# A change to a kernel

A Trainium2 kernel in raw Bass. Each change is traced through the code before it is run; then its result is given, and at the end why.

## The inputs

From the reference program:

~~~python
D_MODEL = 1024
BATCH = 1
SEQ = 512
DEPTH = 1
D_PLE = 256
HEAD_DIM = 64
ROPE_DIM = HEAD_DIM // 4
ROPE_THETA = 500000.0
N_HEADS_A = 8
N_HEADS_B = 8
WIDTH_A = N_HEADS_A * HEAD_DIM
WIDTH_B = N_HEADS_B * HEAD_DIM
N_IDX_HEADS = 8
IDX_DIM = 64
TOPK_MAX = 256
Q_BLOCK = 128
EPS = 1e-6
NEG = -1e30
SPLITS = (WIDTH_A, HEAD_DIM, HEAD_DIM, WIDTH_A,
          N_IDX_HEADS * IDX_DIM, IDX_DIM, N_IDX_HEADS,
          WIDTH_B, WIDTH_B, WIDTH_B, N_HEADS_B, WIDTH_B)
D_IN = sum(SPLITS)
ROPE_THETA_2 = 10000.0
BLOCK = 128
SWA_HEADS = 8
SWA_KV_HEADS = 2
SWA_GROUP = SWA_HEADS // SWA_KV_HEADS
WINDOW = 128
MLA_HEADS = 8
MLA_NOPE_DIM = 64
MLA_ROPE_DIM = 32
MLA_V_DIM = 64
MLA_QK_DIM = MLA_NOPE_DIM + MLA_ROPE_DIM
Q_LORA_RANK = 384
KV_LORA_RANK = 256
D_FF = -(-8 * D_MODEL // (3 * 256)) * 256
IN_WIDTH = int(sum(IN_SIZES))
IN_OFFSETS = [int(v) for v in np.cumsum(IN_SIZES)[:-1]]
_drawn_inputs = setup_inputs
def setup_inputs(seed=0):
    out = dict(first_inputs(seed))
    for name, value in second_inputs(seed + 1).items():
        if name != "x":
            out[name + "_2"] = value
    return out
def setup_inputs(seed=0):
    import zlib
    import numpy as np
    out = dict(_drawn_inputs(seed))
    spreads = {}
    factors = {'g_post': 4.427,
     'g_ple': 4.707,
     'mix_norm_g_2': 8.0,
     'swa_sinks_2': 182.463,
     'q_norm_g_2': 8.0,
     'kv_norm_g_2': 8.0,
     'ffn_norm_g_2': 5.708,
     'final_norm_g_2': 23.931}
    for name, (base, spread) in spreads.items():
        noise = np.random.default_rng([zlib.crc32(name.encode()), seed]).standard_normal(out[name].shape)
        drawn = base * np.exp(spread * noise) if base else spread * noise
        out[name] = __import__('jax').numpy.asarray(drawn.astype(out[name].dtype))
    for name, factor in factors.items():
        out[name] = (out[name] * factor).astype(out[name].dtype)
    return out
~~~

## The kernel

This version passes the check below. Parts that the changes do not touch are left out, as marked.

~~~python
from contextlib import ExitStack
import numpy as np
import concourse.bass as bass
from concourse import mybir
F32 = mybir.dt.float32
F32R = mybir.dt.float32r
BF16 = mybir.dt.bfloat16
ALU = mybir.AluOpType
ACT = mybir.ActivationFunctionType
P = 128
S = 512
NB = S // P
D = 1024
KD = D // P
DH = 64
H = 8
WA = H * DH
TOPK = min(256, S // 4)
EPS = 1e-6
NEG = -1e30
TAKEN = -3e38
D_PLE = 256
QR, KVR, MR = 384, 256, 32
MQK = DH + MR
DFF = 2816
CH = 2048
O_QA, O_KA, O_GA, O_QI, O_KI = 0, 512, 640, 1152, 1664
O_QB, O_KB, O_VB, O_FB, O_GB = 1736, 2248, 2760, 3272, 3280
O2_Q, O2_KV, O2_QL, O2_KVL, O2_GA, O2_GB = 0, 512, 768, 1152, 1440, 2464
SM_W = 208
SM_KI, SM_WI, SM_FB, SM_KA, SM_VA = 0, 64, 72, 80, 144
_C = {}
_at = 0
for _n, _w in (("ident", P), ("cum", 3 * P + S), ("cos1", NB * 8), ("sin1", NB * 8), ("cos2", NB * 32),
               ("sin2", NB * 32), ("cos3", NB * 16), ("sin3", NB * 16), ("band", 2 * P), ("causal", 3 * P + P)):
    _C[_n] = (_at, _w)
    _at += _w
CST_W = _at
GV = {"pre": 0, "post": 8, "ple": 16, "mix": 24, "ffn": 32, "q": 40, "kv": 43}
GV_W = 45
def constants():
    f = np.float32
    c = np.zeros((P, CST_W), f)
    q = np.arange(P)[:, None]
    def put(name, a):
        o, w = _C[name]
        c[:, o:o + w] = a
    put("ident", np.eye(P, dtype=f))
    k = np.arange(4 * P)[None, :] - 3 * P
    put("causal", np.where(k <= q, 0, NEG).astype(f))
    k = np.arange(3 * P + S)[None, :] - 3 * P
    put("cum", np.where(k >= q, 1, 0).astype(f))
    kj = np.arange(2 * P)[None, :]
    diff = q - kj + P
    put("band", np.where((diff >= 0) & (diff < P), 0, NEG).astype(f))
    pos = (np.arange(NB)[None, :, None] * P + np.arange(P)[:, None, None]).astype(f)
    for n, half, freqs in (
        ("1", 8, f(500000.0) ** (-np.arange(8, dtype=f) / f(8))),
        ("2", 32, f(10000.0) ** (-np.arange(0, 64, 2, dtype=f) / f(64))),
        ("3", 16, f(10000.0) ** (-np.arange(0, 32, 2, dtype=f) / f(32))),
    ):
        ang = (pos * freqs.astype(f)[None, None, :]).astype(f)
        put("cos" + n, np.cos(ang).reshape(P, NB * half))
        put("sin" + n, np.sin(ang).reshape(P, NB * half))
    return c
def plan_weights():
    chunks, units = [], {}
    def unit(name, rows, per, pieces):
        first, n = len(chunks), sum(w for _, _, w in pieces)
        sizes = per if isinstance(per, list) else [per] * (rows // P // per)
        k = 0
        for size in sizes:
            off, ps = 0, []
            for arr, col, w in pieces:
                ps.append((arr, k * P, col, w, off))
                off += w
            assert size * n <= CH
            chunks.append((size, n, ps, k))
            k += size
        units[name] = (first, len(sizes), rows // P, n)
    w1, w2 = "w_in", "w_in_2"
    unit("qi", D, [1, 1, 2, 4], [(w1, O_QI, WA)])
    unit("sm", D, 8, [(w1, O_KI, 72), (w1, O_FB, 8), (w1, O_KA, 128)])
    unit("qb", D, 4, [(w1, O_QB, WA)])
    unit("kb", D, 4, [(w1, O_KB, WA)])
    unit("vb", D, 4, [(w1, O_VB, WA)])
    unit("ga", D, 4, [(w1, O_GA, WA)])
    unit("qa", D, 4, [(w1, O_QA, WA)])
    unit("gb", D, 4, [(w1, O_GB, WA)])
    for i in range(4):
        unit(f"m{i}", D, 4, [("w_merge", 512 * i, 512)])
    for i in range(2):
        for n, arr in (("ya", "w_branch_a"), ("yb", "w_branch_b")):
# ... lines 94 to 113 left out
        for n, arr in (("za", "w_o_swa_2"), ("zb", "w_o_mla_2")):
# ... lines 115 to 121 left out
CHUNKS, UNITS = plan_weights()
LAST_OF = {f + n - 1: name for name, (f, n, _, _) in UNITS.items()}
class Attn:
    def __init__(self, name, index, keys):
        self.name, self.index = name, index
        self.units = [(h, b) for h in range(H) for b in range(NB)]
        self.keys = keys
    def queries(self, kb):
        seen = [b for b in range(NB) if self.keys(b)[0] <= kb < self.keys(b)[1]]
        return seen[0], seen[-1] + 1
def causal_keys(b):
    return 0, b + 1
def band_keys(b):
    return max(b - 1, 0), b + 1
ATT = {n: Attn(n, i, k) for i, (n, k) in enumerate((("fox", causal_keys), ("dsa", causal_keys),
                                                    ("swa", band_keys), ("mla", causal_keys)))}
NU = NB * H
SIDE = {"fox": ("ga", "qa"), "dsa": ("m0", "m1"), "swa": ("n0", "n1"), "mla": ("n2", "n3")}
def side_steps(unit, groups):
    first, n, _, _ = UNITS[unit]
    return [(c, j, k) for tiles in groups for c in range(first, first + n) for j in tiles
            for k in range(CHUNKS[c][0])]
SIDE_ALL, SIDE_FROM, SIDE_NEXT = 32, 2, 38
SIDE_FIRST = {"fox": 8, "dsa": 8, "swa": 8, "mla": 16}
SIDE_TAIL = {"fox": (29, 2), "dsa": (29, 2), "swa": (29, 2), "mla": (22, 1)}
SIDE_SPLIT = {"fox": (20, 27), "dsa": (20, 27), "swa": (20, 27), "mla": (12, 19)}
def side_count(name, i):
    first, (start, per) = SIDE_FIRST[name], SIDE_TAIL[name]
    done = first + min(SIDE_ALL - first, max(0, i - SIDE_FROM + 1))
    return done + per * max(0, i - start + 1)
def side_end(name, tile):
    step = 12 + 4 * (tile % 2) + 16 * (tile // 2)
    return next(i for i in range(NU + 9) if side_count(name, i) >= step)
PAIR_HI_AT, PAIR_LO_AT = {1: 1, 5: 2, 13: 3}, {0: 1, 3: 2, 11: 3}
ROUNDS_FIRST, ROUNDS_NEXT = 10, 3
PT_W = NB * (NB + 1)
RING = 5
LAG_R, LAG_T, LAG_HI, LAG_LO, LAG_PV = 2, 4, 4, 5, 8
# ... lines 160 to 162 left out
    def fill(stage, banks):
        use[stage] = []
        for b in banks:
            use[stage].append((b, count[b]))
            count[b] += 1
    four = [0, 1, 2, 3]
    def attention(name):
        a = ATT[name]
        use[name + ".l"], use[name + ".t"], use[name + ".o"] = [], [], []
        for i in range(NU):
            for stage, b in ((".l", (4, 5)[i % 2]), (".t", (6, 7, 3)[i % 3])):
                use[name + stage].append((b, count[b]))
                count[b] += 1
        for h in range(H):
            use[name + ".o"].append((0, count[0]))
            count[0] += 1
        fill(SIDE[name][0], [1, 2, 1, 2])
        fill(SIDE[name][1], [1, 2, 4, 5])
# ... lines 181 to 212 left out
USE = plan_banks()
def build(nc, dram, out):
    ctx = ExitStack()
    with ctx:
        def sb(name, shape, dt=F32):
            return ctx.enter_context(nc.sbuf_tensor(name, shape, dt))
        def sem(name):
            return ctx.enter_context(nc.semaphore(name))
        def place(name, offset, shape, dt=F32):
            with ExitStack() as st:
                if offset:
                    st.enter_context(nc.sbuf_tensor("below_" + name, [P, int(offset * 256)], F32))
                return st.enter_context(nc.sbuf_tensor(name, shape, dt))
# ... lines 226 to 229 left out
        ones = sb("ones", [P, P])
        gv = sb("gv", [P, GV_W])
# ... lines 232 to 239 left out
        qs = sb("qs", [P, 2, H])
        sb("pad", [P, 104])
        w_raw = sb("w_raw", [P, 2, CH])
        w_hi = sb("w_hi", [P, 2, CH], F32R)
        w_lo = sb("w_lo", [P, 2, CH], F32R)
        aH = sb("aH", [P, KD, S], F32R)
        aL = sb("aL", [P, KD, S], F32R)
# ... lines 247 to 250 left out
        xT = place("xT", 0, [P, KD, S])
# ... lines 252 to 258 left out
        sm = place("sm", 94, [P, NB, SM_W])
# ... lines 260 to 314 left out
        NF = DFF // P
# ... lines 316 to 320 left out
        def tab(name):
            o, w = _C[name]
            return cst[:, o - P:o - P + w]
        def rope_tab(name, half):
            return tab(name).rearrange("p (b f) -> p b f", b=NB)
        bank = [ctx.enter_context(nc.psum_tensor(f"bank{i}", [P, S], F32)) for i in range(8)]
        filled = [sem(f"filled{i}") for i in range(8)]
        emptied = [sem(f"emptied{i}") for i in range(8)]
        w_landed = [sem(f"w_landed{i}") for i in range(2)]
        w_hi_ready, w_lo_ready, w_used = sem("w_hi_ready"), sem("w_lo_ready"), sem("w_used")
        x_landed = [sem(f"x_landed{i}") for i in range(4)]
        gains_landed, cst_landed, small_landed, p_landed = sem("gains_landed"), sem("cst_landed"), sem("small_landed"), sem("p_landed")
        ones_ready, half_ready = sem("ones_ready"), sem("half_ready")
        sq_ready, sum_ready, rt_ready = sem("sq_ready"), sem("sum_ready"), sem("rt_ready")
        diag_ready = sem("diag_ready")
        a_hi_ready, a_lo_ready = sem("a_hi_ready"), sem("a_lo_ready")
        roped, kr_copied = sem("roped"), sem("kr_copied")
        logf_ready, cum_stored = sem("logf_ready"), sem("cum_stored")
        cum_landed = [sem(f"cum_landed{i}") for i in range(2)]
        lf_in, lf_ln = sem("lf_in"), sem("lf_ln")
# ... lines 341 to 360 left out
        x_dram = nc.dram_tensor("x_scratch", (P, KD * S), F32, kind="Internal").ap()
        cum_dram = nc.dram_tensor("cum_scratch", (H, S), F32, kind="Internal").ap()
        def pair_hi(part, j):
            return ((tQ, tK)[part][:, :], (qbT, kbT)[part][:, 0, :], (tQ, tK)[part][:, :], (qbT, kbT)[part][:, 1, :])[j].bitcast(F32R)
        def pair_lo(part, j):
            return (qbT, kbT)[part][:, j, :].bitcast(F32R)
        def att_done(name):
            b, n = USE[name + ".o"][H - 1]
            return emptied[b], n + 1
        def wait_filled(eng, stage, i):
            b, n = USE[stage][i]
            eng.wait_ge(filled[b], n + 1)
        def wait_emptied(eng, stage, i):
            b, n = USE[stage][i]
            eng.wait_ge(emptied[b], n + 1)
        def bank_of(stage, i):
            return bank[USE[stage][i][0]]
        def empties(ins, stage, i):
            ins.then_inc(emptied[USE[stage][i][0]], 1)
        def wait_used(eng, c):
            if c in LAST_OF:
                wait_filled(eng, LAST_OF[c], len(USE[LAST_OF[c]]) - 1)
            else:
                eng.wait_ge(w_used, sum(1 for i in range(c + 1) if i not in LAST_OF))
        def p_place(a, h, kb, b):
            if a.keys is band_keys:
                return 2 * NB * (h % 2) + kb + b
            return NB * kb + b if h % 2 == 0 else NB * NB - (NB + 1) * kb + b
        def p_order(a, h, b):
            k0, k1 = a.keys(b)
            return sorted(range(k0, k1), key=lambda kb: p_place(a, h, kb, b))
        def p_views(a, i, pt, part):
            h, b = a.units[i]
            at = [p_place(a, h, kb, b) for kb in p_order(a, h, b)]
            step = at[1] - at[0] if len(at) > 1 else 1
            return pt[:, part, at[0]:at[-1] + 1:step, :]
        def t_view(a, i):
            h, b = a.units[i]
            n = (a.keys(b)[1] - a.keys(b)[0]) * P
            return bank_of(a.name + ".t", i)[:, 0:n].rearrange("p (k q) -> p k q", q=P)
        def w_view(buf, c):
            per, n, _, _ = CHUNKS[c]
            return buf[:, c % 2, 0:per * n].rearrange("p (k n) -> p k n", n=n)
        landed, total = [], [0, 0]
        for c, (_, _, ps, _) in enumerate(CHUNKS):
            total[c % 2] += 16 * len(ps)
            landed.append(total[c % 2])
        block = ctx.enter_context(nc.Block())
        @block.sync
        def _(sp_):
            sp_.dma_start(gv[:], dram["gains"]).then_inc(gains_landed, 16)
            xv = dram["xT"].rearrange("(k p) t -> p k t", p=P)
            def load(c):
                if c >= 2:
                    sp_.wait_ge(w_hi_ready, c - 1)
                    sp_.wait_ge(w_lo_ready, c - 1)
                per, n, ps, _ = CHUNKS[c]
                v = w_view(w_raw, c)
                for arr, r0, c0, w, off in ps:
                    src = dram[arr][0, r0:r0 + per * P, c0:c0 + w].rearrange("(k p) n -> p k n", p=P)
                    sp_.dma_start(v[:, :, off:off + w], src).then_inc(w_landed[c % 2], 16)
            def load_cum(h):
                sp_.dma_start(cB[:, h % 2, :], cum_dram[h:h + 1, :].broadcast_to([P, S])).then_inc(cum_landed[h % 2], 16)
            def stack_head(h):
                sp_.wait_ge(pair_hi_ready, 2 * (h // 2) + 2)
                sp_.wait_ge(pair_lo_ready, 2 * (h // 2) + 2)
                r = slice(DH * (h % 2), DH * (h % 2) + DH)
                hi, lo = ([f(p, h // 2)[r, :] for p in range(2)] for f in (pair_hi, pair_lo))
                for dst, top, bottom in ((fQ[:, h % 2, :], hi[0], lo[0]), (fK[:, h % 2, 0, :], hi[1], hi[1]),
                                         (fK[:, h % 2, 1, :], lo[1], lo[1])):
                    sp_.dma_start(dst[0:DH].bitcast(F32), top.bitcast(F32)).then_inc(head_landed[h % 2], 16)
                    sp_.dma_start(dst[DH:P].bitcast(F32), bottom.bitcast(F32)).then_inc(head_landed[h % 2], 16)
            for i in range(4):
                sp_.dma_start(xT[:, 2 * i:2 * i + 2, :], xv[:, 2 * i:2 * i + 2, :]).then_inc(x_landed[i], 16)
                if i < 2:
                    load(i)
            sp_.dma_start(bfg[:], dram["b_forget"].broadcast_to([P, H])).then_inc(small_landed, 16)
            sp_.dma_start(snk[:, 0, :], dram["swa_sinks_2"].broadcast_to([P, H])).then_inc(small_landed, 16)
            for c in range(2, len(CHUNKS)):
                load(c)
                if c == UNITS["qi"][0] + 2:
                    sp_.dma_start(ident[:], dram["cst"][:, 0:P]).then_inc(cst_landed, 16)
                    sp_.dma_start(cst[:], dram["cst"][:, P:]).then_inc(cst_landed, 16)
                if c == UNITS["vb"][0]:
                    wait_emptied(sp_, "cum", 0)
                    sp_.dma_start(cum_dram, cT[:, :]).then_inc(cum_stored, 16)
                    sp_.wait_ge(cum_stored, 16)
                    for h in range(2):
                        load_cum(h)
                if c == UNITS["ga"][0] + 1:
# ... lines 451 to 457 left out
                if c == UNITS["wo0"][0] + 1:
                    sp_.wait_ge(u_lo_ready, 16)
                    sp_.dma_start(xT[:], xv).then_inc(x_back, 16)
                if c == UNITS["ya0"][0]:
                    sp_.wait_ge(u_lo_ready, 8)
                    sp_.dma_start(pr[:], dram["pT"].rearrange("(k p) t -> p k t", p=P)).then_inc(p_landed, 16)
                if c == UNITS["skv"][0]:
                    sp_.wait_ge(x_new, 16)
                    sp_.dma_start(x_dram, xT[:].rearrange("p k t -> p (k t)")).then_inc(x_stored, 16)
                if c == UNITS["za0"][0]:
                    wait_emptied(sp_, "mla.o", H - 1)
                    sp_.dma_start(xT[:].rearrange("p k t -> p (k t)"), x_dram).then_inc(x_back, 16)
                if c == UNITS["down"][0] + 4:
                    sp_.wait_ge(ff_lo, NF)
                    sp_.dma_start(gfin[:], dram["final_norm_g_2"].broadcast_to([P, D])).then_inc(small_landed, 16)
            for b in range(NB):
                sp_.wait_ge(fin_ready, b + 1)
                sp_.dma_start(out[0, b * P:(b + 1) * P, :], xr[:, b, :]).then_inc(stored, 16)
            sp_.wait_ge(stored, 16 * NB)
        @block.gpsimd
        def _(pool):
            pool.memset(ones[:], 1.0).then_inc(ones_ready, 1)
            next_chunk = [0]
            def lo_through(c_end):
                for c in range(next_chunk[0], min(c_end + 1, len(CHUNKS))):
                    n = CHUNKS[c][0] * CHUNKS[c][1]
                    pool.wait_ge(w_hi_ready, c + 1)
                    pool.tensor_tensor(out=w_lo[:, c % 2, 0:n], in0=w_raw[:, c % 2, 0:n],
                                       in1=w_hi[:, c % 2, 0:n].bitcast(F32), op=ALU.subtract).then_inc(w_lo_ready, 1)
                    next_chunk[0] = c + 1
            for u, t in (("qb", qbT), ("kb", kbT)):
                lo_through(UNITS[u][0] + UNITS[u][1] + 1)
                wait_emptied(pool, "norm1", 1)
                for j in range(NB):
                    wait_emptied(pool, u, j)
                    pool.tensor_tensor(out=t[:, j, :], in0=t[:, j, :], in1=rB[:], op=ALU.mult).then_inc(qb_scaled, 1)
            def lo_quarter(c, q):
                n = CHUNKS[c][0] * CHUNKS[c][1] // 4
                at = slice(q * n, q * n + n)
                if q == 0:
                    pool.wait_ge(w_hi_ready, c + 1)
                ins = pool.tensor_tensor(out=w_lo[:, c % 2, at], in0=w_raw[:, c % 2, at],
                                         in1=w_hi[:, c % 2, at].bitcast(F32), op=ALU.subtract)
                if q == 3:
                    ins.then_inc(w_lo_ready, 1)
                    next_chunk[0] = c + 1
            def scale_rows(name, sc_):
                a = ATT[name]
                for i in range(NU):
                    h, b = a.units[i]
                    n = (a.keys(b)[1] - a.keys(b)[0]) * P
                    pool.wait_ge(row_inv, a.index * NU + i + 1)
                    s = sc_[:, i % RING, 0:n]
                    pool.tensor_scalar(s, s, rsum[:, i:i + 1], 1.0, ALU.mult, ALU.mult).then_inc(scaled, 1)
                    if name == "fox" and i in PAIR_LO_AT:
                        split_pair(PAIR_LO_AT[i])
# ... lines 514 to 516 left out
                    if name == "mla" and b == NB - 2 and h + 2 < H:
                        pool.wait_ge(scaled, a.index * NU + i + 1)
                        split_head(h + 2)
            def split_pair(j):
                for p, t in enumerate((qbT, kbT)):
                    pool.wait_ge(pair_hi_ready, 2 * j + p + 1)
                    pool.tensor_tensor(out=pair_lo(p, j), in0=t[:, j, :], in1=pair_hi(p, j).bitcast(F32),
                                       op=ALU.subtract).then_inc(pair_lo_ready, 1)
            def split_head(h):
                for p, (t, m_) in enumerate(((mqT, mQ), (mkT, mK))):
                    pool.wait_ge(mla_hi_ready, 2 * h + p + 1)
                    pool.tensor_tensor(out=m_[0:MQK, h % 2, 1, :], in0=t[0:MQK, h, :],
                                       in1=m_[0:MQK, h % 2, 0, :].bitcast(F32), op=ALU.subtract).then_inc(mla_lo_ready, 1)
                pool.wait_ge(mla_lo_ready, 2 * h + 2)
            lo_through(UNITS["ga"][0])
            pool.wait_ge(qb_scaled, 8)
            split_pair(0)
            lo_through(UNITS["ga"][0] + 1)
# ... lines 535 to 537 left out
            lo_through(UNITS["n0"][0] + 1)
            scale_rows("swa", sc2)
            lo_through(UNITS["n2"][0] + 1)
            for h in range(2):
                split_head(h)
            scale_rows("mla", sc2)
            lo_through(len(CHUNKS) - 1)
        @block.scalar
        def _(act):
            nxt = [0]
            def hi_through(c_end):
                for c in range(nxt[0], min(c_end + 1, len(CHUNKS))):
                    n = CHUNKS[c][0] * CHUNKS[c][1]
                    act.wait_ge(w_landed[c % 2], landed[c])
                    if c >= 2:
                        wait_used(act, c - 2)
                    act.activation(w_hi[:, c % 2, 0:n], w_raw[:, c % 2, 0:n], ACT.Copy).then_inc(w_hi_ready, 1)
                    nxt[0] = c + 1
            def ahead(unit):
                first, n, _, _ = UNITS[unit]
                hi_through(first + n)
            def evac(stage, i, dst, src=None, scale=1.0):
                wait_filled(act, stage, i)
                src = bank_of(stage, i)[:] if src is None else src
                empties(act.activation(dst, src, ACT.Copy, scale=scale), stage, i)
            def square(n, j, src):
                base = 8 * (n - 1)
                if base + j >= 2:
                    act.wait_ge(sum_ready, base + j - 1)
                act.activation(sq[:, j % 2, :], src, ACT.Square).then_inc(sq_ready, 1)
            def rms(n):
                wait_filled(act, f"norm{n}", 0)
                empties(act.activation(rT[:], bank_of(f"norm{n}", 0)[:, 0:NB], ACT.Sqrt, scale=1.0 / D, bias=EPS),
                        f"norm{n}", 0)
            def hi_half(c, q):
                n = CHUNKS[c][0] * CHUNKS[c][1] // 2
                at = slice(q * n, q * n + n)
                if q == 0:
                    act.wait_ge(w_landed[c % 2], landed[c])
                    wait_used(act, c - 2)
                ins = act.activation(w_hi[:, c % 2, at], w_raw[:, c % 2, at], ACT.Copy)
                if q == 1:
                    ins.then_inc(w_hi_ready, 1)
                    nxt[0] = c + 1
            def silu(g, j):
                wait_emptied(act, ("ga", "gb")[g], j)
                t = (gA, gB)[g][:, j, :]
                act.activation(t, t, ACT.Silu).then_inc(gate_ready, 1)
            def gate_sigmoid(block, q):
                wait_emptied(act, ("m", "n")[block - 1] + str(q // NB), q % NB)
                t = (gates1, gates2)[block - 1][q]
                act.activation(t, t, ACT.Sigmoid).then_inc(sg_ready, 1)
            def exps(name, sc_, pt, att):
                a = ATT[name]
                scale = MQK ** -0.5 if name == "mla" else DH ** -0.5
                for i in range(NU + LAG_PV + 1):
# ... lines 594 to 598 left out
                    if LAG_HI <= i < NU + LAG_HI:
# ... lines 600 to 602 left out
                        wait_filled(act, name + ".t", u)
                        act.activation(p_views(a, u, pt, 0), t_view(a, u), ACT.Copy).then_inc(p_hi, 1)
                    if 0 <= i < NU:
                        h, b = a.units[i]
# ... lines 607 to 622 left out
                        hi_half(UNITS[SIDE[name][1]][0] + 2, i - SIDE_NEXT)
            def split_high(tm_, st, n_roped):
                act.wait_ge(roped, n_roped)
                for b in range(NB):
                    act.activation(st[:, b, :, 0:DH], tm_[:, b, :].rearrange("p (h d) -> p h d", h=H),
                                   ACT.Copy).then_inc(split_hi, 1)
            def twice_high(dst, src):
                for c in range(2):
                    act.activation(dst[:, :, c * DH:(c + 1) * DH], src, ACT.Copy).then_inc(split_hi, 1)
            act.wait_ge(gains_landed, 16)
            for j in range(KD):
                act.wait_ge(x_landed[j // 2], 16)
                act.activation(aH[:, j, :], xT[:, j, :], ACT.Copy, scale=gv[:, GV["pre"] + j:GV["pre"] + j + 1]).then_inc(a_hi_ready, 1)
                square(1, j, xT[:, j, :])
                if j % 2 == 1 or j == 0:
                    hi_through((j + 1) // 2)
            hi_through(UNITS["sm"][0])
            rms(1)
            act.wait_ge(rt_ready, 1)
            ahead("qi")
            for b in range(NB):
                evac("qi", b, tmI[:, b, :], scale=rT[:, b:b + 1])
            ahead("sm")
            for b in range(NB):
                evac("sm", b, sm[:, b, :], src=bank_of("sm", b)[:, 0:SM_W], scale=rT[:, b:b + 1])
# ... lines 648 to 673 left out
            for b in range(NB):
                wait_filled(act, "vb", b)
                act.activation(vbS[:, 0, b, :], bank_of("vb", b)[:], ACT.Copy, scale=rT[:, b:b + 1]).then_inc(split_hi, 1)
            hi_through(UNITS["ga"][0] + 1)
            exps("fox", sp, pT, attB)
# ... lines 679 to 702 left out
            def sums_high(base, y, z_hi, next_y, next_w):
                for t in range(KD):
                    if t == 3:
                        hi_through(UNITS[next_y][0])
                    if t == 4:
                        hi_through(UNITS[next_w][0])
                    act.wait_ge(z_ready, base + t + 1)
                    act.activation(z_hi[t], y[:, t, :], ACT.Copy).then_inc(u_hi_ready, 1)
# ... lines 711 to 847 left out
        def _(dve):
            steps, ropes = [0], [0]
            def link(ins):
                steps[0] += 1
                ins.then_inc(dve_step, 1)
                dve.wait_ge(dve_step, steps[0])
            def mult(o, a, b):
                return dve.tensor_tensor(out=o, in0=a, in1=b, op=ALU.mult)
            def add_sq(n, j):
                base = 8 * (n - 1)
                dve.wait_ge(sq_ready, base + j + 1)
                if j == 0:
                    if n > 1:
                        wait_filled(dve, f"norm{n - 1}", 0)
                    dve.tensor_copy(ssum[:], sq[:, 0, :]).then_inc(sum_ready, 1)
                else:
                    dve.wait_ge(sum_ready, base + j)
                    dve.tensor_tensor(out=ssum[:], in0=ssum[:], in1=sq[:, j % 2, :], op=ALU.add).then_inc(sum_ready, 1)
            def rms(n):
                wait_emptied(dve, f"norm{n}", 0)
                dve.reciprocal(rT[:], rT[:]).then_inc(rt_ready, 1)
                dve.wait_ge(rt_ready, n)
                for b in range(NB):
                    ins = dve.tensor_scalar(rB[:, b * P:(b + 1) * P], ident[:], rT[:, b:b + 1], None, ALU.mult)
                ins.then_inc(diag_ready, 1)
                wait_filled(dve, f"norm{n}", 1)
                empties(dve.tensor_copy(rB[:], bank_of(f"norm{n}", 1)[:]), f"norm{n}", 1)
                wait_emptied(dve, f"norm{n}", 1)
            def rope(x, shape, half, cos, sin, t0, t1):
                x1, x2 = x[..., 0:half], x[..., half:2 * half]
                mult(t0, x2, sin)
                mult(t1, x1, sin)
                mult(x1, x1, cos)
                link(mult(x2, x2, cos))
                dve.tensor_tensor(out=x1, in0=x1, in1=t0, op=ALU.subtract)
                dve.tensor_tensor(out=x2, in0=x2, in1=t1, op=ALU.add).then_inc(roped, 1)
                ropes[0] += 1
                dve.wait_ge(roped, ropes[0])
            def rope_blocks(x, heads, half, which, rp):
                cos, sin = (rope_tab(n + which, half).rearrange("p b (o f) -> p b o f", o=1)
                            .broadcast_to([P, NB, heads, half]) for n in ("cos", "sin"))
                n = NB * heads * half
                t0, t1 = (rp[:, i, 0:n].rearrange("p (b h f) -> p b h f", b=NB, h=heads) for i in range(2))
                rope(x, None, half, cos, sin, t0, t1)
            def rope_block(x, b, heads, half, which, rp):
                cos, sin = (rope_tab(n + which, half)[:, b:b + 1, :].broadcast_to([P, heads, half])
                            for n in ("cos", "sin"))
                n = heads * half
                t0, t1 = (rp[:, i, 0:n].rearrange("p (h f) -> p h f", h=heads) for i in range(2))
                rope(x, None, half, cos, sin, t0, t1)
            def evac(stage, i, dst, src=None):
                wait_filled(dve, stage, i)
                empties(dve.tensor_copy(dst, bank_of(stage, i)[:] if src is None else src), stage, i)
            def softmax(name, sc_, pt, k_bias):
                a = ATT[name]
                scale = MQK ** -0.5 if name == "mla" else DH ** -0.5
                for i in range(NU + LAG_LO):
# ... lines 905 to 940 left out
                    for j in range(NB):
                        if i == side_end(name, j) + 1:
                            gate_tile(SIDE[name][0], j, {"fox": gA[:, j, :], "dsa": gates1[j], "swa": gates2[j],
                                                         "mla": gates2[2 * NB + j]}[name])
            def gate_tile(unit, j, dst):
                wait_filled(dve, unit, j)
                empties(mult(dst, bank_of(unit, j)[:], rB[:]), unit, j)
            def split_pair(j):
                if j:
                    for h in range(2):
                        dve.wait_ge(head_landed[h], 96 * (2 if j == 3 else 1))
                for p, t in enumerate((qbT, kbT)):
                    dve.tensor_copy(pair_hi(p, j), t[:, j, :]).then_inc(pair_hi_ready, 1)
            def split_head(h):
                if h >= 2:
                    wait_filled(dve, "mla.l", NB * (h - 1) - 1)
                for t, m_ in ((mqT, mQ), (mkT, mK)):
                    dve.tensor_copy(m_[0:MQK, h % 2, 0, :], t[0:MQK, h, :]).then_inc(mla_hi_ready, 1)
            splits = [0]
            def split_low(tm_, st):
                for b in range(NB):
                    splits[0] += 1
                    dve.wait_ge(split_hi, splits[0])
                    dve.tensor_tensor(out=st[:, b, :, DH:P], in0=tm_[:, b, :].rearrange("p (h d) -> p h d", h=H),
                                      in1=st[:, b, :, 0:DH].bitcast(F32), op=ALU.subtract).then_inc(split_lo, 1)
            def twice_low(dst, hi, src):
                splits[0] += 2
                dve.wait_ge(split_hi, splits[0])
                for c in range(2):
                    dve.tensor_tensor(out=dst[:, :, c * DH:(c + 1) * DH], in0=src,
                                      in1=hi[:, :, c * DH:(c + 1) * DH].bitcast(F32), op=ALU.subtract).then_inc(split_lo, 1)
            def blend(base, names, y, part, z_hi, z_lo, gates):
                def low(t):
                    dve.wait_ge(u_hi_ready, 2 * base + 8 + t + 1)
                    dve.tensor_tensor(out=z_lo[t], in0=y[:, t, :], in1=z_hi[t].bitcast(F32),
                                      op=ALU.subtract).then_inc(u_lo_ready, 1)
                for half in range(2):
                    a, b = (f"{n}{half}" for n in names)
# ... lines 979 to 986 left out
                        wait_filled(dve, b, j)
                        empties(mult(part[:, t % 2, :], bank_of(b, j)[:], gates[8 + t]), b, j)
                        wait_emptied(dve, b, j)
                        dve.tensor_tensor(out=y[:, t, :], in0=y[:, t, :], in1=part[:, t % 2, :],
                                          op=ALU.add).then_inc(z_ready, 1)
                        if j >= 1:
                            low(t - 1)
                    low(NB * half + NB - 1)
            dve.wait_ge(gains_landed, 16)
            for j in range(KD):
                dve.wait_ge(a_hi_ready, j + 1)
                dve.scalar_tensor_tensor(out=aL[:, j, :], in0=xT[:, j, :], scalar=gv[:, GV["pre"] + j:GV["pre"] + j + 1],
                                         in1=aH[:, j, :].bitcast(F32), op0=ALU.mult, op1=ALU.subtract).then_inc(a_lo_ready, 1)
                add_sq(1, j)
            rms(1)
            dve.wait_ge(cst_landed, 32)
            dve.tensor_copy(ident16[:], ident[:])
            dve.tensor_copy(diag16[:], tab("causal")[:, 3 * P:4 * P]).then_inc(half_ready, 1)
            dve.wait_ge(small_landed, 32)
            tm4 = tmI[:, :, :].rearrange("p b (h d) -> p b h d", h=H)
            for b in range(NB):
                wait_emptied(dve, "qi", b)
            rope_blocks(tm4, H, 8, "1", rp)
            for b in range(NB):
                wait_emptied(dve, "sm", b)
            z = lf[:, 0, :].rearrange("p (b h) -> p b h", b=NB)
            link(dve.tensor_tensor(out=z, in0=sm[:, :, SM_FB:SM_FB + H],
# ... lines 1014 to 1029 left out
            dve.wait_ge(lf_ln, 1)
            dve.tensor_tensor(out=lf[:, 3, :], in0=lf[:, 2, :], in1=lf[:, 1, :], op=ALU.subtract).then_inc(logf_ready, 1)
            span = {1: (0, 2 * P), 2: (2 * P, 5 * P), 3: (5 * P, 9 * P)}
            for i in range(24):
# ... lines 1034 to 1052 left out
            def top_rounds(n):
                for r in range(n):
                    for b in range(1, NB):
                        lo, hi = span[b]
                        ins = dve.max(out=m8[:, b - 1, :], in_=sc[:, lo:hi])
                    link(ins)
                    for b in range(1, NB):
                        lo, hi = span[b]
                        ins = dve.match_replace(out=sc[:, lo:hi], in_to_replace=m8[:, b - 1, :], in_values=sc[:, lo:hi],
                                                imm_value=TAKEN)
                    link(ins)
# ... lines 1064 to 1072 left out
            def fox_bias(h, b):
                if b == 0:
                    dve.wait_ge(cum_landed[h % 2], 16 * (h // 2 + 1))
                return cB[:, h % 2, 0:(b + 1) * P]
# ... lines 1077 to 1110 left out
            def residual(n, gname, after, gnext):
                for j in range(9):
                    if j < 8:
                        g = gv[:, GV[gname] + j:GV[gname] + j + 1]
                        link(dve.scalar_tensor_tensor(out=tmp[:, j % 2, :], in0=oT[:, j, :], scalar=g, in1=rB[:],
                                                      op0=ALU.mult, op1=ALU.mult))
                        dve.tensor_tensor(out=xT[:, j, :], in0=xT[:, j, :], in1=tmp[:, j % 2, :],
                                          op=ALU.add).then_inc(x_new, 1)
                    if j >= 1:
                        low_x(n, j - 1, gnext)
                        if after:
                            add_sq(after, j - 1)
            def low_x(n, j, gnext):
                dve.wait_ge(a_hi_ready, 8 * n + j + 1)
                g = 1.0 if gnext is None else gv[:, GV[gnext] + j:GV[gnext] + j + 1]
                dve.scalar_tensor_tensor(out=aL[:, j, :], in0=xT[:, j, :], scalar=g, in1=aH[:, j, :].bitcast(F32),
                                         op0=ALU.mult, op1=ALU.subtract).then_inc(a_lo_ready, 1)
# ... lines 1128 to 1261 left out
        def _(pe):
            def open_bank(stage, i):
                b, n = USE[stage][i]
                if n:
                    pe.wait_ge(emptied[b], n)
                return bank[b]
            def fills(ins, stage, i):
                ins.then_inc(filled[USE[stage][i][0]], 1)
            def gemm(unit, in_hi, in_lo, token_major, in_ready=None, between=None, k_first=0, by_rows=False):
                first, n_chunks, _, _ = UNITS[unit]
                for c in range(first, first + n_chunks):
                    if c != first + n_chunks - 1 or by_rows:
                        for k in range(CHUNKS[c][0]):
                            if between and CHUNKS[c][3] + k == UNITS[unit][2] - 1:
                                between()
                            for j in range(4):
                                part(unit, c, j, in_hi, in_lo, token_major, in_ready, k_first, k, k + 1)
                    else:
                        for j in range(4):
                            part(unit, c, j, in_hi, in_lo, token_major, in_ready, k_first, 0, CHUNKS[c][0])
# ... lines 1282 to 1313 left out
            def norm(n):
                pe.wait_ge(sum_ready, 8 * n)
                o = open_bank(f"norm{n}", 0)
                for b in range(NB):
                    ins = pe.matmul(o[:, b:b + 1], ssum[:, b * P:(b + 1) * P], ones[:, 0:1], start=True, stop=True)
                fills(ins, f"norm{n}", 0)
            def spread(n):
                pe.wait_ge(diag_ready, n)
                o = open_bank(f"norm{n}", 1)
                fills(pe.matmul(o[:], ones[:], rB[:], start=True, stop=True), f"norm{n}", 1)
            def turn_tile(stage, i, src, rows=P):
                o = open_bank(stage, i)
                for b in range(NB):
                    ins = pe.transpose(o[0:rows, b * P:(b + 1) * P], src(b), ident[:])
                fills(ins, stage, i)
            def side(name, at, to):
                units = SIDE[name]
                steps = [(u, *s) for u, groups in zip(units, (((0, 1), (2, 3)), (range(NB),))) for s in side_steps(u, groups)]
                for u, c, j, k in steps[at:to]:
                    part(u, c, j, aH, aL, u == "qa", None, 0, k, k + 1)
# ... lines 1334 to 1383 left out
            def stacked(q, k):
                return lambda h, qs_, ks_: ((q(h)[:, qs_], k(h, 0)[:, ks_]), (q(h)[:, qs_], k(h, 1)[:, ks_]))
            def a_ready(n):
                def wait(kk):
                    pe.wait_ge(a_hi_ready, 8 * n + kk + 1)
                    pe.wait_ge(a_lo_ready, 8 * n + kk + 1)
                return wait
            def u_from(stage, n):
                def wait(kk):
                    if stage:
                        wait_emptied(pe, stage, n + kk)
                    else:
                        pe.wait_ge(u_lo_ready, n + kk + 1)
                return wait
            pe.wait_ge(ones_ready, 1)
            gemm("qi", aH, aL, True, a_ready(0), lambda: norm(1), by_rows=True)
            spread(1)
            gemm("sm", aH, aL, True)
            gemm("qb", aH, aL, False)
            pe.wait_ge(cst_landed, 32)
            pe.wait_ge(half_ready, 1)
            pe.wait_ge(split_lo, NB)
            for j in range(H):
                turn_tile("t.qi", j, lambda b: spI[:, b, j, :].bitcast(F32))
            pe.wait_ge(split_lo, NB + 2)
            for j in range(2):
                turn_tile("t.ki", j, lambda b: kdI[:, j, b, :].bitcast(F32))
            for j in range(H):
                wait_emptied(pe, "t.qi", j)
            for j in range(2):
                wait_emptied(pe, "t.ki", j)
# ... lines 1415 to 1488 left out
            def turn_mq(i):
                pe.wait_ge(roped, 6 + 2 * NB + i)
                for j in range(4):
                    turn_tile(f"t.mq{i}", j, lambda b: uq[i][:, b, j * MQK:(j + 1) * MQK], rows=MQK)
            def turn_mk(i):
                pe.wait_ge(kr_copied, 2)
                pe.wait_ge(mk_ready, 4 * i + 4)
                for j in range(4):
                    turn_tile(f"t.mk{i}", j, lambda b: mk[i][:, b, j, :], rows=MQK)
# ... lines 1498 to 1511 left out
            def mla_scores(h, qs_, ks_):
                q, k = mQ[0:MQK, h % 2], mK[0:MQK, h % 2]
                return ((q[:, 0, qs_], k[:, 0, ks_]), (q[:, 0, qs_], k[:, 1, ks_]), (q[:, 1, qs_], k[:, 0, ks_]))
# ... lines 1515 to 1551 left out
NAMES = ["w_in", "w_branch_a", "w_branch_b", "w_merge", "w_out", "w_ple", "w_ple_gate", "b_forget",
         "w_in_2", "swa_sinks_2", "w_uq_2", "w_ukv_2", "w_o_swa_2", "w_o_mla_2", "w_out_2", "w_gate_2",
         "w_up_2", "w_down_2"]
def kernel(**inputs):
# ... lines 1556 to 1566 left out
    dram = {n: nc.dram_tensor(f"in_{n}", a.shape, mybir.dt.from_np(a.dtype), kind="ExternalInput").ap()
            for n, a in arrays.items()}
    out = nc.dram_tensor("out_x", (1, S, D), F32, kind="ExternalOutput").ap()
# ... lines 1570 to 1573 left out
~~~

## The check

Each version is built for the chip and then run in the instruction-level simulator with its race detector on. The run must end, and the outputs must be finite and agree with the reference within bounds. A version can fail by a data race, a semaphore race, a deadlock, NaN or inf, wrong values, a read of memory that it has not written, or a refusal by the build. The simulator fills memory that was never written with NaN and refuses most reads of bytes that still belong to an earlier tile.

## Change 1, to the kernel above

~~~diff
--- before.py
+++ after.py
@@ -38,6 +38,11 @@
 CST_W = _at
 GV = {"pre": 0, "post": 8, "ple": 16, "mix": 24, "ffn": 32, "q": 40, "kv": 43}
 GV_W = 45
+X_PIECES = ((0, 1), (1, 2), (2, 4), (4, 6), (6, 8))
+W_PIECES = ((0, 1), (1, 2), (2, 4), (4, 6), (6, 8))
+WARM = 10
+def piece_of(pieces, k):
+    return next(n for n, (a, b) in enumerate(pieces) if a <= k < b)
 def constants():
     f = np.float32
     c = np.zeros((P, CST_W), f)
@@ -79,7 +84,7 @@
             k += size
         units[name] = (first, len(sizes), rows // P, n)
     w1, w2 = "w_in", "w_in_2"
-    unit("qi", D, [1, 1, 2, 4], [(w1, O_QI, WA)])
+    unit("qi", D, 4, [(w1, O_QI, WA)])
     unit("sm", D, 8, [(w1, O_KI, 72), (w1, O_FB, 8), (w1, O_KA, 128)])
     unit("qb", D, 4, [(w1, O_QB, WA)])
     unit("kb", D, 4, [(w1, O_KB, WA)])
@@ -328,7 +333,9 @@
         emptied = [sem(f"emptied{i}") for i in range(8)]
         w_landed = [sem(f"w_landed{i}") for i in range(2)]
         w_hi_ready, w_lo_ready, w_used = sem("w_hi_ready"), sem("w_lo_ready"), sem("w_used")
-        x_landed = [sem(f"x_landed{i}") for i in range(4)]
+        x_landed = [sem(f"x_landed{i}") for i in range(len(X_PIECES))]
+        qi_landed = [sem(f"qi_landed{i}") for i in range(len(W_PIECES))]
+        qi_hi, qi_lo = sem("qi_hi"), sem("qi_lo")
         gains_landed, cst_landed, small_landed, p_landed = sem("gains_landed"), sem("cst_landed"), sem("small_landed"), sem("p_landed")
         ones_ready, half_ready = sem("ones_ready"), sem("half_ready")
         sq_ready, sum_ready, rt_ready = sem("sq_ready"), sem("sum_ready"), sem("rt_ready")
@@ -398,12 +405,23 @@
             h, b = a.units[i]
             n = (a.keys(b)[1] - a.keys(b)[0]) * P
             return bank_of(a.name + ".t", i)[:, 0:n].rearrange("p (k q) -> p k q", q=P)
+        def qi_step(buf, k):
+            return buf[:, k // 4, 512 * (k % 4):512 * (k % 4) + 512]
+        def qi_ready(eng, part_, k):
+            steps_ready, chunks_ready = ((qi_hi, w_hi_ready), (qi_lo, w_lo_ready))[part_]
+            if k % 4 == 3:
+                eng.wait_ge(chunks_ready, k // 4 + 1)
+            else:
+                eng.wait_ge(steps_ready, 3 * (k // 4) + k % 4 + 1)
+        def qi_done(ins, part_, k):
+            steps_ready, chunks_ready = ((qi_hi, w_hi_ready), (qi_lo, w_lo_ready))[part_]
+            ins.then_inc(chunks_ready if k % 4 == 3 else steps_ready, 1)
         def w_view(buf, c):
             per, n, _, _ = CHUNKS[c]
             return buf[:, c % 2, 0:per * n].rearrange("p (k n) -> p k n", n=n)
         landed, total = [], [0, 0]
         for c, (_, _, ps, _) in enumerate(CHUNKS):
-            total[c % 2] += 16 * len(ps)
+            total[c % 2] += 16 * len(ps) if c >= 2 else 0
             landed.append(total[c % 2])
         block = ctx.enter_context(nc.Block())
         @block.sync
@@ -430,15 +448,19 @@
                                          (fK[:, h % 2, 1, :], lo[1], lo[1])):
                     sp_.dma_start(dst[0:DH].bitcast(F32), top.bitcast(F32)).then_inc(head_landed[h % 2], 16)
                     sp_.dma_start(dst[DH:P].bitcast(F32), bottom.bitcast(F32)).then_inc(head_landed[h % 2], 16)
-            for i in range(4):
-                sp_.dma_start(xT[:, 2 * i:2 * i + 2, :], xv[:, 2 * i:2 * i + 2, :]).then_inc(x_landed[i], 16)
-                if i < 2:
-                    load(i)
+            arr, _, c0, w, _ = CHUNKS[0][2][0]
+            for i in range(len(X_PIECES)):
+                a, b = X_PIECES[i]
+                sp_.dma_start(xT[:, a:b, :], xv[:, a:b, :]).then_inc(x_landed[i], 16)
+                a, b = W_PIECES[i]
+                src = dram[arr][0, a * P:b * P, c0:c0 + w].rearrange("(k p) n -> p k n", p=P)
+                dst = w_raw[:, a // 4, 512 * (a % 4):512 * (a % 4) + 512 * (b - a)]
+                sp_.dma_start(dst.rearrange("p (k n) -> p k n", n=w), src).then_inc(qi_landed[i], 16)
             sp_.dma_start(bfg[:], dram["b_forget"].broadcast_to([P, H])).then_inc(small_landed, 16)
             sp_.dma_start(snk[:, 0, :], dram["swa_sinks_2"].broadcast_to([P, H])).then_inc(small_landed, 16)
             for c in range(2, len(CHUNKS)):
                 load(c)
-                if c == UNITS["qi"][0] + 2:
+                if c == UNITS["sm"][0]:
                     sp_.dma_start(ident[:], dram["cst"][:, 0:P]).then_inc(cst_landed, 16)
                     sp_.dma_start(cst[:], dram["cst"][:, P:]).then_inc(cst_landed, 16)
                 if c == UNITS["vb"][0]:
@@ -477,7 +499,8 @@
         @block.gpsimd
         def _(pool):
             pool.memset(ones[:], 1.0).then_inc(ones_ready, 1)
-            next_chunk = [0]
+            next_chunk = [2]
+            pool.wait_ge(w_lo_ready, 2)
             def lo_through(c_end):
                 for c in range(next_chunk[0], min(c_end + 1, len(CHUNKS))):
                     n = CHUNKS[c][0] * CHUNKS[c][1]
@@ -544,7 +567,7 @@
             lo_through(len(CHUNKS) - 1)
         @block.scalar
         def _(act):
-            nxt = [0]
+            nxt = [2]
             def hi_through(c_end):
                 for c in range(nxt[0], min(c_end + 1, len(CHUNKS))):
                     n = CHUNKS[c][0] * CHUNKS[c][1]
@@ -629,13 +652,17 @@
             def twice_high(dst, src):
                 for c in range(2):
                     act.activation(dst[:, :, c * DH:(c + 1) * DH], src, ACT.Copy).then_inc(split_hi, 1)
+            act.wait_ge(ones_ready, 1)
+            act.activation(qs[:, 0, 0:1], ones[:, 0:1], ACT.Square)
             act.wait_ge(gains_landed, 16)
-            for j in range(KD):
-                act.wait_ge(x_landed[j // 2], 16)
-                act.activation(aH[:, j, :], xT[:, j, :], ACT.Copy, scale=gv[:, GV["pre"] + j:GV["pre"] + j + 1]).then_inc(a_hi_ready, 1)
-                square(1, j, xT[:, j, :])
-                if j % 2 == 1 or j == 0:
-                    hi_through((j + 1) // 2)
+            for j in range(KD + 1):
+                if j < KD:
+                    act.wait_ge(x_landed[piece_of(X_PIECES, j)], 16)
+                    act.activation(aH[:, j, :], xT[:, j, :], ACT.Copy, scale=gv[:, GV["pre"] + j:GV["pre"] + j + 1]).then_inc(a_hi_ready, 1)
+                    act.wait_ge(qi_landed[piece_of(W_PIECES, j)], 16)
+                    qi_done(act.activation(qi_step(w_hi, j), qi_step(w_raw, j), ACT.Copy), 0, j)
+                if j >= 1:
+                    square(1, j - 1, xT[:, j - 1, :])
             hi_through(UNITS["sm"][0])
             rms(1)
             act.wait_ge(rt_ready, 1)
@@ -993,13 +1020,18 @@
                             low(t - 1)
                     low(NB * half + NB - 1)
             dve.wait_ge(gains_landed, 16)
-            for j in range(KD):
-                dve.wait_ge(a_hi_ready, j + 1)
-                dve.scalar_tensor_tensor(out=aL[:, j, :], in0=xT[:, j, :], scalar=gv[:, GV["pre"] + j:GV["pre"] + j + 1],
-                                         in1=aH[:, j, :].bitcast(F32), op0=ALU.mult, op1=ALU.subtract).then_inc(a_lo_ready, 1)
-                add_sq(1, j)
+            for j in range(KD + 1):
+                if j < KD:
+                    dve.wait_ge(a_hi_ready, j + 1)
+                    dve.scalar_tensor_tensor(out=aL[:, j, :], in0=xT[:, j, :], scalar=gv[:, GV["pre"] + j:GV["pre"] + j + 1],
+                                             in1=aH[:, j, :].bitcast(F32), op0=ALU.mult, op1=ALU.subtract).then_inc(a_lo_ready, 1)
+                    qi_ready(dve, 0, j)
+                    qi_done(dve.tensor_tensor(out=qi_step(w_lo, j), in0=qi_step(w_raw, j), in1=qi_step(w_hi, j).bitcast(F32),
+                                              op=ALU.subtract), 1, j)
+                if j >= 1:
+                    add_sq(1, j - 1)
+            dve.wait_ge(cst_landed, 32)
             rms(1)
-            dve.wait_ge(cst_landed, 32)
             dve.tensor_copy(ident16[:], ident[:])
             dve.tensor_copy(diag16[:], tab("causal")[:, 3 * P:4 * P]).then_inc(half_ready, 1)
             dve.wait_ge(small_landed, 32)
@@ -1396,7 +1428,29 @@
                         pe.wait_ge(u_lo_ready, n + kk + 1)
                 return wait
             pe.wait_ge(ones_ready, 1)
-            gemm("qi", aH, aL, True, a_ready(0), lambda: norm(1), by_rows=True)
+            for _ in range(WARM):
+                pe.matmul(bank[7][:, 0:P], ones[:], ones[:], start=True, stop=True)
+            for k in range(KD):
+                if k == KD - 1:
+                    norm(1)
+                for m in range(3):
+                    if m == 0:
+                        pe.wait_ge(a_hi_ready, k + 1)
+                        qi_ready(pe, 0, k)
+                    elif m == 1:
+                        pe.wait_ge(a_lo_ready, k + 1)
+                    else:
+                        qi_ready(pe, 1, k)
+                    for j in range(NB):
+                        if k == 0 and m == 0:
+                            open_bank("qi", j)
+                        tok = slice(j * P, (j + 1) * P)
+                        ins = pe.matmul(bank_of("qi", j)[:], (aH, aL, aH)[m][:, k, tok], qi_step((w_hi, w_hi, w_lo)[m], k),
+                                        start=(k == 0 and m == 0), stop=(k == KD - 1 and m == 2), skip_group_check=True)
+                        if k == KD - 1 and m == 2:
+                            fills(ins, "qi", j)
+                        elif k == 3 and m == 2 and j == NB - 1:
+                            ins.then_inc(w_used, 1)
             spread(1)
             gemm("sm", aH, aL, True)
             gemm("qb", aH, aL, False)
~~~

### Trace

1. Hunks in order.
   - Constants: adds `X_PIECES`, `W_PIECES`, `WARM`, `piece_of`.
   - `plan_weights`: `qi` goes from four chunks of 1, 1, 2, 4 row tiles to two of 4.
   - Semaphores: five `x_landed`, five `qi_landed`, plus `qi_hi`, `qi_lo`.
   - Helpers `qi_step`, `qi_ready`, `qi_done`; `landed` no longer counts chunks 0 and 1.
   - SP: interleaved piece DMAs into `xT` and `w_raw`; constants now load at `c == UNITS["sm"][0]`.
   - Pool: starts at chunk 2 behind `w_lo_ready >= 2`.
   - ACT: starts at chunk 2, adds a Square into `qs`, makes `w_hi` per step, squares one trip later.
   - DVE: makes `w_lo` per step, adds squares one trip later, waits for `cst_landed` before `rms(1)`.
   - PE: ten matmuls into bank 7, then a hand-written `qi` product.

2. Weight layout. `qi_step(buf, k)` is `buf[:, k // 4, 512 * (k % 4)...]`: k=0 is slot 0 columns 0–511, k=3 slot 0 columns 1536–2047, k=7 slot 1 columns 1536–2047. The DMA pieces give (0,1) slot 0 0–511; (1,2) 512–1023; (2,4) 1024–2047; (4,6) slot 1 0–1023; (6,8) 1024–2047. Source rows are `a * P:b * P`, columns `c0 = O_QI`, w = 512. All eight tiles land once, none past CH = 2048. Each piece has its own semaphore, which fits the Trainium skill's DMA page: only the full 16 means landed, and the page advises one semaphore per in-flight slot.

3. Do later chunk numbers break? `qi` is chunks 0, 1 and `sm` is chunk 2, formerly 4; all following chunks move by two, so slot parity is unchanged. `landed[2]` is 3·16 = 48 on `w_landed[0]`, exactly what `load(2)` adds. The conditional in `total[c % 2] += 16 * len(ps) if c >= 2 else 0` covers the whole product. `load(4)` waits `w_hi_ready >= 3`, after ACT saw the 48, so two loads of one slot do not mix counts. Consistent.

4. Step semaphores. `qi_ready` for k = 0, 1, 2, 4, 5, 6 asks 1, 2, 3, 4, 5, 6 of `qi_hi` or `qi_lo`; k = 3, 7 ask 1, 2 of `w_hi_ready` or `w_lo_ready`. `qi_done` increments the same ones. Can Pool and DVE both satisfy an early wait on `w_lo_ready`? DVE gives counts 1 and 2; Pool gives its first only after `pool.wait_ge(w_lo_ready, 2)`, so count 3 is always Pool's. No semaphore race.

5. Reuse of slot 0. `load(2)` overwrites `w_raw` slot 0 after `w_hi_ready >= 1` and `w_lo_ready >= 1`, raised by the k=3 ACT and DVE instructions, the last readers on FIFO queues. ACT's write of `w_hi` for chunk 2 runs `wait_used(act, 0)`. Chunk 0 is not in `LAST_OF`, so it needs `w_used >= 1`, raised by PE at k=3, m=2, j=3, the last matmul on that slot; the tensor-engine page of the Trainium skill says matmuls complete in program order. Pool's chunk 2 waits `w_hi_ready >= 3`, inheriting this. Chunk 3 waits chunk 1, the last of `qi`, through `filled` of the last `qi` bank, raised at k=7, m=2, j=3. Closed.

6. Deadlock in the first loops? ACT trip j issues hi(j), weight hi(j), then square(j−1), which waits `sum_ready >= j−2` for j ≥ 3. DVE trip j needs `a_hi_ready >= j+1`, weight hi(j), then `sq_ready >= j`.
   - Trip 3: ACT's square(2) needs one sum, made by DVE in trip 1, whose needs are hi(1), weight hi(1), square(0), all already issued.
   - Trip 8: square(7) needs sum 6, DVE's add_sq(5) from trip 6.
   - DVE's add_sq(7) then raises `sum_ready` to 8.
   Nothing waits on PE here. The two `sq` slots keep their guard: square(j) overwrites the slot read by add_sq(j−2). Runs out.

7. PE's `norm(1)` before k=7 needs `sum_ready >= 8`, which step 6 supplies without PE. After its loop ACT runs `hi_through(2)`: it needs `w_used` 1 (PE at k=3, before norm) and `w_landed[0]` 48 from `load(2)`, released at trip 3. Then ACT's `rms(1)` meets the filled norm bank. DVE waits `cst_landed >= 32`: SP issues those two DMAs after `load(2)`, before `load(3)`, so nothing needs DVE's later work. DVE then takes `rT`, writes diagonals into `rB`, and PE's `spread(1)` follows. Moving this wait forward puts `ident` ahead of its read in `rms`. No cycle.

8. The `qi` product. Per k and j: aH·w_hi, aL·w_hi, aH·w_lo, 24 matmuls per bank; `start` at k=0, m=0, `stop` at k=7, m=2. Stationary is [128, 128] tokens, moving [128, 512], output one whole bank. Waits cover `aH`, `w_hi` at m=0, `aL` at m=1, `w_lo` at m=2. `open_bank` runs for each j before its first write. Does `norm(1)` with its own `start` clear `qi` bits? Its bank comes from `USE`, whose rows for it are left out; the norm already sat before the last k of an open `qi` group, and the diff leaves the bank plan alone.

9. Warm matmuls: `ones` is F32, written by Pool, and PE waits `ones_ready`. [128, 128] into bank 7 is legal. Could another engine be in bank 7? Readers wait `filled[7]`, which these do not raise; the next PE owner writes later in PE order and must start with a clearing matmul, else bits matter. The printed matmul groups (`norm`, `spread`) start with `start=True`; bank 7's attention users are transposes, which overwrite. Closed.

10. The ACT Square into `qs[:, 0, 0:1]` reads `ones` after its wait. Its result is meant to be thrown away. A later writer of `qs` lies in lines left out; any engine that follows an ACT semaphore raised after this point is behind it, since ACT is FIFO and the first such increment is `a_hi_ready`. `qs` comes from `sb`, before the `place` overlays, so it shares no bytes with `xT`.

11. The DVE subtraction has F32 inputs through bitcast and an F32R output, two SBUF operands starting at partition 0: legal, and the quadrant warning does not apply. Later squares read `xT` longer, but DVE leaves its loop only after `sq_ready` 8, and ACT evacuates `qi` afterwards. Eight semaphores are added; the printed ones are far under 256.

12. No fault is left standing. The riskiest access is the refill of slot 0 by `load(2)` and chunk 2, closed by the k=3 increments of `w_hi_ready`, `w_lo_ready` and `w_used`. The forecast is a pass; what remains is the left-out lines.

Verdict before the run: it passes the check (chance of passing: 87 in 100).

### Result

The version passed the check. It also gave the right result on a Trainium2 chip.

## Why change 1 passed

A near version failed with a semaphore race:

~~~text
SemaphoreRace: Pool (I-480) increments semaphore 119:w_lo_ready from 2 to 3 and is not ordered after SP (I-74)'s wait for it >= 2, which can be met by DVE (I-2811) (incremented it to 2) and also by this update: on hardware the wait may pass after either.
~~~

From that version to this one:

~~~diff
--- before.py
+++ after.py
@@ -501,4 +501,5 @@
             pool.memset(ones[:], 1.0).then_inc(ones_ready, 1)
             next_chunk = [2]
+            pool.wait_ge(w_lo_ready, 2)
             def lo_through(c_end):
                 for c in range(next_chunk[0], min(c_end + 1, len(CHUNKS))):
~~~

The place that could most easily have broken is the count of `w_lo_ready`, which now has two writers. `qi_done(..., 1, j)` on DVE raises it at j = 3 and j = 7; Pool raises it from chunk 2 on. `load(3)` on SP waits `w_lo_ready` >= 2 before refilling slot 1 of `w_raw`, the slot DVE reads at steps 4 to 7.

Pool's chunk 2 otherwise waits only `w_hi_ready` >= 3. ACT reaches that after its own step 7, `w_landed[0]` and `w_used` >= 1, and its last square needs just `sum_ready` >= 6, which `add_sq(5)` gives in DVE trip 6. Nothing there orders Pool after DVE's step 7, so Pool could supply the second increment and SP could refill slot 1 under DVE's read.

The near version lacks exactly `pool.wait_ge(w_lo_ready, 2)`, and its message names Pool's increment, SP's wait for >= 2 and the DVE increment that should meet it. With the line, Pool can only make 3 and later values. The rule comes from the message: a wait must not be meetable by a different, unordered increment. The chip run of this version passed; no chip run of the near version is shown.

The trace in hindsight. Step 4 decided it: it asked whether Pool and DVE could both satisfy an early `w_lo_ready` wait and closed that with `pool.wait_ge(w_lo_ready, 2)`, the line the near version lacks. Recounted: 24 matmuls per `qi` bank, eight added semaphores, `landed[2]` = 48.

Step 12 ranks the `load(2)` refill of slot 0 as riskiest; the near run shows `load(3)` and slot 1. Steps 8, 9 and 10 leaned on left-out lines: the norm bank, the next user of bank 7, the later writer of `qs`. For this version the pass settles those doubts in the simulator, and the chip gave the right result.

To carry over. When a change moves the first increments of a counting semaphore to another engine, check that each later increment is ordered after the earlier ones or after the waits that count them, so that no existing threshold can be met by the wrong increment.
